# A change to a kernel

A Trainium2 kernel in raw Bass. Each change is traced through the code before it is run; then its result is given, and at the end why.

## The inputs

From the reference program:

~~~python
D_MODEL = 1024
BATCH = 1
SEQ = 256
DEPTH = 1
RET_HEADS = 8
RET_DK = 64
RET_DV = 128
RET_CHUNK = 128
ROPE_BASE = 10000.0
SB_HEADS = 8
SB_DH = 64
SB_BLOCK = 128
PEER_HEADS = 8
N_KEYS = 128
N_EXPERTS = N_KEYS * N_KEYS
PEER_TOPK = 16
PEER_DKEY = 256
PEER_CHUNK = 128
EPS = 1e-6
RET_QK = RET_HEADS * RET_DK
RET_V = RET_HEADS * RET_DV
SB_W = SB_HEADS * SB_DH
IN_SIZES = (RET_QK, RET_QK, RET_V, RET_V, SB_W, SB_W, SB_W, D_MODEL, D_MODEL)
IN_WIDTH = sum(IN_SIZES)
DEPTH_2 = 2
CHUNK = 64
N_MIXERS = 2
N_A_LAYERS = (DEPTH_2 + 1) // 2
N_B_LAYERS = DEPTH_2 // 2
SGU_CHUNK = 2 * CHUNK
SGU_HALF = D_MODEL
SGU_GROUPS = 16
SGU_GROUP_DIM = SGU_HALF // SGU_GROUPS
RWKV_HEAD_DIM = 64
RWKV_HEADS = D_MODEL // RWKV_HEAD_DIM
DECAY_LORA = 64
AAA_LORA = 64
GATE_LORA = 160
GN_EPS = 64e-5
N_SHIFT_MIX = 6
FFN_DIM = 2816
CONV_WIDTH = 3
RMS_EPS = 1e-6
_drawn_inputs = setup_inputs
def setup_inputs(seed=0):
    out = dict(first_inputs(seed))
    for name, value in second_inputs(seed + 1).items():
        if name != "x":
            out[name + "_2"] = value
    return out
def setup_inputs(seed=0):
    import zlib
    import numpy as np
    out = dict(_drawn_inputs(seed))
    spreads = {}
    factors = {'ret_k_norm': 2.995,
     'ret_group_norm': 2.78,
     'sb_q_norm': 3.978,
     'sb_k_norm': 4.257,
     'sgu_b_in_2': 3.666,
     'sgu_g_v_2': 5.213,
     'rwkv_w1_2': 8.0,
     'rwkv_w2_2': 8.0,
     'rwkv_a0_2': 3.331,
     'rwkv_a1_2': 8.0,
     'rwkv_a2_2': 8.0,
     'rwkv_k_k_2': 3.266,
     'rwkv_ln_w_2': 3.01,
     'rwkv_ln_b_2': 7.784,
     'ffn_conv_b_2': 3.216}
    for name, (base, spread) in spreads.items():
        noise = np.random.default_rng([zlib.crc32(name.encode()), seed]).standard_normal(out[name].shape)
        drawn = base * np.exp(spread * noise) if base else spread * noise
        out[name] = __import__('jax').numpy.asarray(drawn.astype(out[name].dtype))
    for name, factor in factors.items():
        out[name] = (out[name] * factor).astype(out[name].dtype)
    return out
~~~

## The kernel

This version passes the check below. Parts that the changes do not touch are left out, as marked.

~~~python
import numpy as np
import concourse.bass as bass
from concourse import mybir
P = 128
D = 1024
KT = D // P
SEQ = 256
TC = SEQ // P
HEADS = 8
DK = 64
DV = 128
N_KEYS = 128
# ... lines 13 to 16 left out
RCH = 64
NRC = SEQ // RCH
PAIRS = 8
# ... lines 20 to 30 left out
RQ, RK, RV, SQ, SK, SV, RG, GA, GB = 0, 512, 1024, 2048, 2560, 3072, 3584, 4608, 5632
# ... lines 32 to 51 left out
RAW_SLOTS = 5
# ... lines 53 to 55 left out
UNIT_AT = {}
_at = 0
for _n, _w in UNIT_PARTS:
    UNIT_AT[_n] = _at
    _at += _w
N_UNITS = _at
# ... lines 62 to 64 left out
IN_RING = {}
# ... lines 66 to 68 left out
SLOT_OF = [n % RAW_SLOTS if n < UNIT_AT["LORA1"] else (n - UNIT_AT["LORA1"]) % RAW_SLOTS for n in range(N_UNITS)]
# ... lines 70 to 72 left out
SPARSE = 64
DENSE = SEQ - SPARSE
PARTS = P // SPARSE
PICKED = SLOTS // PARTS
# ... lines 77 to 95 left out
class Steps:
    def __init__(self, eng, sem):
        self.eng, self.sem, self.n = eng, sem, 0
    def mark(self, ins):
        ins.then_inc(self.sem, 1)
        self.n += 1
    def sync(self):
        self.eng.wait_ge(self.sem, self.n)
# ... lines 104 to 106 left out
def build(nc, d_x, d_const, d_param, d_rows, d_ring, d_k12, d_u, d_v, d_up, d_down, d_brow, d_final, d_out, upto=99):
    plan = BankPlan()
    sems = {}
    def S(name):
        if name not in sems:
            sems[name] = nc.alloc_semaphore(name)
        return sems[name]
# ... lines 114 to 130 left out
    X = keep("X", [TC, D])
    XN = keep("XN", [TC, D])
    XN_AT = at - TC * D
    XT = keep("XT", [KT, SEQ])
    XT_AT = at - KT * SEQ
# ... lines 136 to 138 left out
    stat = keep("stat", [512])
    EXTRA_AT = at
# ... lines 141 to 153 left out
    def C(name):
        a, w = CONST_AT[name]
        return const[:, a:a + w]
# ... lines 157 to 284 left out
    mx_gate = view("mx_gate", XN_AT, [KT, SEQ])
# ... lines 286 to 289 left out
    rT, kT, kkT = (r_k_a[:, i, :, :] for i in range(3))
    sgT, aaT, gT = unit("sgT", 9), unit("aaT", 6), unit("gT", 7)
# ... lines 292 to 294 left out
    ssT, kfT, rateT = unit("ssT", 8), kT, bonusT
    clT = view("clT", DECAY_AT, [KT, SEQ])
    starts = view("starts", BROW_AT, [KT * SEQ])
    decT = clT
    incT = view("incT", XT_AT, [KT, SEQ])
    one_less_ka = stat[:, 360:360 + KT]
    lora = view("lora", EXTRA_AT, [4, SEQ])
# ... lines 302 to 313 left out
    m_ex, m_y, m_x2, m_y2, m_x4, m_y4 = ([by_head(f"{n}{e}", w[i]) for e, w in enumerate(lane_at)] for i, n in enumerate(("m_ex", "m_y", "m_x2", "m_y2", "m_x4", "m_y4")))
# ... lines 315 to 328 left out
    late_shifts = [by_head(f"shift{c}", w) for c, w in ((1, XT_AT + 1536), (2, SG_AT + 1536), (3, MASKS_AT))]
    assert MASKS_AT + 512 <= CONST_W
    shift = [vst[:, 0, :, :]] + [t[:, :, :] for t in late_shifts]
    dec_end = stat[:, 256:256 + 32].rearrange("p (m c) -> p m c", m=PAIRS)
# ... lines 333 to 338 stand in the diff
        return lambda r, p: t[r, p, :]
    def part_of(t, i):
        return lambda r, p: t[r, p, i, :]
    def hi_tile(h):
        late = {UNIT_AT["WO"] + 1: unit_hi[1], UNIT_AT["WO"] + 2: unit_hi[0], UNIT_AT["WO"] + 3: last_hi}
        return late.get(SPLIT_UNITS[h], unit_hi[h % HI_SLOTS])
    banks = nc.alloc_psum_tensor("bank", [P, 8 * 512], F32)
# ... lines 346 to 351 left out
    drained = [S(f"bank{b}_drained") for b in range(8)]
    raw_loaded = [S(f"raw{i}_loaded") for i in range(RAW_SLOTS)]
    release = {}
# ... lines 355 to 361 stand in the diff
        b, _, fills = plan.at[name]
        eng.wait_ge(filled[b], fills)
        return PS[b]
    def wait_drained(eng, name):
        b, k, _ = plan.at[name]
        eng.wait_ge(drained[b], k + 1)
    def drain(name, ins):
        ins.then_inc(drained[plan.at[name][0]], 1)
    def norm_ss(i, c, j):
        return stat[:, 4 * i + 2 * c + j:4 * i + 2 * c + j + 1]
    def norm_sd(i, c):
        return stat[:, 28 + 2 * i + c:29 + 2 * i + c]
    def norm_rs(i, c):
        return stat[:, 42 + 2 * i + c:43 + 2 * i + c]
    def eps_of_token(c):
        return stat[:, 488 + c:489 + c]
    def wait_rs(eng, i):
        eng.wait_ge(S("rs_ready"), 2 * i + 2)
# ... lines 380 to 387 left out
    def wait_x(eng, i, c, j):
        if i == 0:
            eng.wait_ge(S(f"x{c}_loaded"), 16)
        elif i % 2:
            wait_drained(eng, ({1: "wo", 3: "so", 5: "wo2"}[i], j, c))
        else:
            eng.wait_ge(S("experts_added" if i == 2 else "ffn_added"), {2: 0, 4: 0, 6: 4}[i] + 2 * c + j + 1)
# ... lines 395 to 401 left out
    def wait_x_hi(eng, i, b, k=None):
        n = 4 if i in split_by_token else 2
        turn = turn_order.get(i, range(4)).index(b)
        eng.wait_ge(S("x_hi_ready"), split_before[i] + n * turn + (n if k is None else k % n + 1))
    def wait_x_lo(eng, i, b):
        if i in (1, 2):
            eng.wait_ge(S("x_lo_ready"), 4 * i - 3 + b)
        else:
            wait_drained(eng, ("xt", i, b))
# ... lines 411 to 417 left out
    with nc.Block() as block:
        @block.tensor
        def _(pe):
            mm = nc.tensor.matmul
            def fill(name, fills=1):
                b, k, _ = plan.take(name, fills)
                if k:
                    pe.wait_ge(drained[b], k)
                return PS[b]
            def full(name, ins):
                ins.then_inc(filled[plan.at[name][0]], 1)
            def release_when_filled(n, name):
                b, _, fills = plan.at[name]
                release[n] = (filled[b], fills)
# ... lines 432 to 461 left out
            def rows_first(name, n, x_hi_, x_lo_, i, groups):
                outs = [fill((name, 0, c)) for c in range(TC)]
# ... lines 464 to 500 left out
            def rows(name, n, j, x_hi_, x_lo_, halves=2, arrived=None, tokens_last=False, between=None):
                outs = [fill((name, j, c)) for c in range(TC)]
# ... lines 503 to 557 left out
            def first_cols(name, n, x_hi_, x_lo_, i):
                units = [parts(n + b, KT) for b in range(2)]
                outs = [fill((name, b)) for b in range(2)]
# ... lines 561 to 825 left out
            for place in whole_tile[0:3]:
                output(N_KEYS // ROWS_RING - 1, ROWS_RING - 1, [place], last=True).then_inc(S("first_rows_summed"), 1)
# ... lines 828 to 973 left out
            def second_products(b):
                outs = [fill((name, b)) for name in ("w2", "a2")]
# ... lines 976 to 983 left out
            wait_loaded(pe, UNIT_AT["LORA2"])
# ... lines 985 to 988 left out
            release_when_filled(UNIT_AT["LORA2"], ("a2", 3))
            for b in range(4):
# ... lines 991 to 994 left out
                if b == 0:
                    pe.wait_ge(S("masks_loaded"), 16)
                    for n in range(4):
                        pe.wait_ge(S("kk_sq_ready"), n + 1)
                        o = fill(("kn", n))
# ... lines 1000 to 1014 stand in the diff
            for j in range(2):
# ... lines 1016 to 1032 stand in the diff
                    for par in range(2):
                        r = head(par)
                        start = first and (closed or i == 0)
                        ends[par] = mm(o[r, i * width:(i + 1) * width], lhs(r, p), rhs(r, p), start=start, stop=last, skip_group_check=not closed)
                return ends
            def products(name, lhs, rhs):
                full_by_heads(name, add_products(fill(name, 2), lhs, rhs))
            def wide_products(name, lhs, rhs):
                for b in range(2):
                    full_by_heads(name + (b,), add_products(fill(name + (b,), 2), lhs, rhs, range(4 * b, 4 * b + 4), 2 * DK))
            ident_of = lambda r, p: ident[r, r]
            r_and_a = lambda c: lambda r, p: r_k_a[r, 0:3:2, p, c * RCH:(c + 1) * RCH]
            a_of, r_of, b_of, k_of = (lambda c, t=t: of_chunk(t, c) for t in (kkT, rT, aaT, kfT))
# ... lines 1046 to 1100 left out
            def step_rhs(c):
# ... lines 1102 to 1104 left out
                ends = add_products(o, ak_of(c), v_of(c), closed=False, last=c == 0)
                if c:
                    made(c - 1, "ds")
                    ends = add_products(o, a_of(c), by_pair(st[c % 2]), closed=False, first=False)
# ... lines 1109 to 1112 left out
            def step_add(c):
                made(c, "kt", "bt")
                o = fill(("ds", c), 2)
                add_products(o, kt_of(c), v_of(c), closed=False, last=False)
                made(c, "u")
                full_by_heads(("ds", c), add_products(o, bt_of(c), by_pair(u8), closed=False, first=False))
            def step_out_state(c):
                add_products(fill(("y_", c), 2), r_of(c), by_pair(st[c % 2]), closed=False, last=False)
            def step_out(c, state=True):
                if c == 0:
                    fill(("y_", c), 2)
                elif state:
                    step_out_state(c)
                o = PS[plan.at[("y_", c)][0]]
                add_products(o, rk_of(c), v_of(c), closed=False, first=c == 0, last=False)
                made(c, "u")
                full_by_heads(("y_", c), add_products(o, rb_of(c), by_pair(u8), closed=False, first=False))
            pe.wait_ge(S("chunks_ready"), 1)
            plan.hold([])
# ... lines 1132 to 1137 stand in the diff
            by_token(1)
            for c in first:
                fourths(c, c)
            for c in first:
# ... lines 1142 to 1148 left out
            for c in first:
                blocks_of_32(c, c)
            k_with_both(2)
            for c in first:
# ... lines 1153 to 1158 stand in the diff
            x_of_chunk(c)
            pe.wait_ge(S("vst_loaded"), 16 * 8)
            step_rhs(0)
            by_token(2)
# ... lines 1163 to 1187 left out
            def turned(th):
# ... lines 1189 to 1191 left out
                for b in range(2):
                    o = fill(("yt", th, b), 2)
                    ends = [None, None]
# ... lines 1195 to 1235 left out
        def _(sp):
            def load(n, free=False, after=None):
                if BEFORE[n] is not None and not free:
                    wait_released(sp, BEFORE[n])
                raw, src = unit_raw[SLOT_OF[n]], d_ring[IN_RING[n]]
                if n == UNIT_AT["LORA1"]:
                    for i in range(2):
                        sp.dma_start(lora1[:, 0, :, i, :], src[:, 512 * i:512 * i + 512].rearrange("p (k n) -> p k n", k=KT)).then_inc(raw_loaded[SLOT_OF[n]], 16)
# ... lines 1244 to 1249 stand in the diff
                            wait_filled(sp, after[i])
                        w = slice(512 * i, 512 * i + 512)
                        sp.dma_start(raw[:, w], src[:, w]).then_inc(raw_loaded[SLOT_OF[n]], 16)
                else:
                    sp.dma_start(raw[:, :], src).then_inc(raw_loaded[SLOT_OF[n]], 16)
# ... lines 1255 to 1257 left out
            sp.dma_start(unit_raw[0][:, 1024:], d_ring[IN_RING[0]][:, 1024:]).then_inc(raw_loaded[0], 16)
# ... lines 1259 to 1265 left out
            last = {1: UNIT_AT["BRET"], 2: UNIT_AT["WQ"]}.get(upto, UNIT_AT["SV"])
# ... lines 1267 to 1351 left out
            if upto >= 7:
# ... lines 1353 to 1364 left out
                for c in range(NRC):
                    for par in range(2):
                        src = vtok[RCH * (c % 2):RCH * (c % 2) + RCH, c // 2, :].rearrange("p (m q v) -> p m q v", m=PAIRS, q=2)[:, :, par, :]
                        sp.dma_start(vst[RCH * par:RCH * par + RCH, c, :, :], src).then_inc(S("vst_loaded"), 16)
# ... lines 1369 to 1393 left out
        def _(act):
# ... lines 1395 to 1412 left out
            def rs_row_copied(i):
                o = wait_filled(act, ("rs_row", i))
                drain(("rs_row", i), A(rs_row, o[:, 0:SEQ], ACT.Copy))
# ... lines 1416 to 1422 left out
            def norm_split(i, gain, banks=range(4)):
                hi = xu_hi if i in (1, 3, 5) else x_hi
                for b in banks:
                    o = wait_filled(act, ("xt", i, b))
                    for k, w, part in turned_parts(i, b, o):
                        A(hi[:, k, w], part, ACT.Copy, scale=col(gain, k)).then_inc(S("x_hi_ready"), 1)
            made = [0]
            def units_ahead(last):
                while made[0] <= last:
# ... lines 1432 to 1439 left out
                    A(hi_tile(h)[:, :], unit_raw[SLOT_OF[n]][:, :], ACT.Copy).then_inc(S("unit_hi_ready"), 1)
            def copy(name, dst, scale=1.0):
                o = wait_filled(act, name)
                drain(name, A(dst, o[:, :], ACT.Copy, scale=scale))
# ... lines 1444 to 1449 left out
            A(unit_hi[0][:, 1024:], unit_raw[0][:, 1024:], ACT.Copy).then_inc(S("unit_hi_ready"), 1)
# ... lines 1451 to 1457 left out
            def gated(j):
                for c in range(TC):
                    o = wait_filled(act, ("proj", j, c))
                    drain(("proj", j, c), A(proj[:, c, j * 512:(j + 1) * 512], o[:, :], ACT.Silu if j < 9 else ACT.Sigmoid, scale=norm_rs(0, c)))
            def rows_squared(p):
                for n in range(2):
# ... lines 1464 to 1466 left out
                    for c in range(TC):
                        at_ = 400 + 2 * h + c
                        A(ret_junk[:, 2 * n + c, :], o[:, c * DV:(c + 1) * DV], ACT.Square, accum_out=stat[:, at_:at_ + 1]).then_inc(S("ret_squared"), 1)
                act.wait_ge(S("ret_squared"), 4 * p + 4)
                w = slice(416 + 4 * p, 420 + 4 * p)
                A(stat[:, w], stat[:, 400 + 4 * p:404 + 4 * p], ACT.Sqrt, scale=1.0 / DV, bias=eps).then_inc(S("ret_sd"), 1)
            def retention_hi(b):
                hi_of(("rt", b), ret_hi[:, 2 * b:2 * b + 2, :], ("ret_group_norm", 2 * b))
            for j in range(N_WIN):
# ... lines 1476 to 1504 left out
                if upto >= 2 and j in (0, 1, 4, 5):
                    act.wait_ge(S("qk_ms"), s + 1)
                    for c in range(TC):
                        a, z = 16 * s + HEADS * c, 16 * s + HEADS * (c + 1)
                        A(stat[:, 128 + a:128 + z], stat[:, 64 + a:64 + z], ACT.Sqrt, scale=1.0 / DK, bias=eps_of_token(c)).then_inc(S("qk_sd"), 1)
# ... lines 1510 to 1546 left out
            def rows_hi_of(i, q):
                act.wait_ge(S(f"u{q}_loaded"), i * 16 + 16)
                A(rows_hi[q % 2][:, :], rows_raw[q][:, :], ACT.Copy).then_inc(S("u_hi_ready"), 1)
# ... lines 1550 to 1558 left out
            def hidden_lo_part(t, q):
                act.wait_ge(S("hidden_filled"), t + 1)
                A(hidden_lo[:, :], PS[q % 4][:, 0:SEQ], ACT.Copy).then_inc(S("hidden_lo_ready"), 1)
# ... lines 1562 to 1582 left out
            def half_round(i, first=False):
                for q in range(ROWS_RING):
# ... lines 1585 to 1590 left out
                    A(rows_hi[q % 2][:, :], rows_raw[q][:, :], ACT.Copy).then_inc(S("u_hi_ready"), 1)
# ... lines 1592 to 1600 left out
            def activations_hi(t, p):
                A(a_hi[p % 2][:, :, :], table[:, bass.ds(t, 2), 0:DENSE], ACT.Copy).then_inc(S("a_hi_ready"), 1)
                A(a_lo[p % 2][:, :, DENSE:], table[:, bass.ds(t, 2), P:DENSE], ACT.Copy).then_inc(S("a_hi_ready"), 1)
            def output_round(i, first=False, last=False):
                for q in range(ROWS_RING):
# ... lines 1606 to 1611 left out
                    A(rows_hi[q % 2][:, :], rows_raw[q][:, :], ACT.Copy).then_inc(S("v_hi_ready"), 1)
# ... lines 1613 to 1654 left out
            for c in range(TC):
                A(sq_junk[:, c, :], vv[:, c, :], ACT.Square, accum_out=stat[:, 432 + c:433 + c]).then_inc(S("vv_ss"), 1)
            act.wait_ge(S("ms_ready"), 1)
            A(stat[:, 434:436], stat[:, 434:436], ACT.Sqrt).then_inc(S("sd_ready"), 1)
            units_ahead(UNIT_AT["SU"] + 3)
            def u_gelu(b):
# ... lines 1661 to 1663 left out
                drain(("su", b), t)
# ... lines 1665 to 1667 left out
            for b in range(4):
# ... lines 1669 to 1673 left out
                A(y_hi[:, 2 * b:2 * b + 2, :], PS[plan.at[("sp", b)][0]][:, :], ACT.Copy).then_inc(S("y_hi_ready"), 1)
# ... lines 1675 to 1678 left out
            def feed_forward(l):
# ... lines 1680 to 1682 left out
                def hi_up(n, s, turn, half=None):
                    for v in range(2) if half is None else (half,):
                        act.wait_ge(S(f"up{s}{v}_loaded"), turn + (before[s] + 16))
                        A(whole(up_hi[s][v]), whole(up_raw[l][s][v]), ACT.Copy).then_inc(S(f"up_hi{v}_ready"), 1)
                def hi_down(n, s, turn):
                    act.wait_ge(S(f"down{s}_loaded"), turn + (before[s] + 16))
                    A(whole(down_hi[s]), whole(down_raw[s]), ACT.Copy).then_inc(S("down_hi_ready"), 1)
                def block_(n, s, first):
                    if not first:
                        act.wait_ge(S("h_raw_ready"), n + (base_ - 1))
                    for j in range(4):
                        act.wait_ge(S("up_filled"), n * 4 + (4 * base_ + j + 1))
                        A(acc[:, s, j, :], PS[j][:, 0:SEQ], ACT.Copy).then_inc(S("tap2_ready"), 1)
# ... lines 1696 to 1701 left out
                    A(whole(h_hi[s]), whole(h_raw[s]), ACT.Copy).then_inc(S("h_hi_ready"), 1)
# ... lines 1703 to 1733 left out
            for b in range(4):
                o = wait_filled(act, ("xt", 4, b))
                A(XT[:, 2 * b:2 * b + 2, :], o[:, :].rearrange("p (m t) -> p m t", m=2), ACT.Copy).then_inc(S("xt_copied"), 1)
            def mix_hi_of(name):
                _, x, _ = mixes[MIX.index(name)]
                for k in range(KT):
                    act.wait_ge(S("mix_ready"), KT * MIX.index(name) + k + 1)
                    A(splits[name][0][:, k, :], x[:, k, :], ACT.Copy, scale=col("norm_mix1", k)).then_inc(S("mx_hi_ready"), 1)
# ... lines 1742 to 1745 left out
            drain(("lora1",), A(lora[64:128, 0, :], o[64:128, 0:SEQ], ACT.Copy))
            units_ahead(UNIT_AT["K"] + 2)
            for b in range(4):
# ... lines 1749 to 1753 left out
                for name, dst, bias in (("w2", sgT, "w0"), ("a2", aaT, "a0")):
# ... lines 1755 to 1757 left out
                    drain((name, b), t)
# ... lines 1759 to 1777 left out
            g1 = unit_raw[SLOT_OF[UNIT_AT["GATE1"]]]
            for k in range(KT):
                w = g1[:, k * 160:(k + 1) * 160]
                t = A(w, w, ACT.Copy, scale=col("norm_mix1", k))
# ... lines 1782 to 1791 left out
            units_ahead(UNIT_AT["V"])
            copy(("r", 2), rT[:, 4:6, :])
            units_ahead(UNIT_AT["V"] + 1)
            copy(("r", 3), rT[:, 6:8, :])
# ... lines 1796 to 1803 stand in the diff
            A(sgT[:, :, :], sgT[:, :, :], ACT.Exp, scale=DECAY_SCALE).then_inc(S("exp_ready"), 1)
            A(decT[:, :, :], clT[:, :, :], ACT.Exp, scale=DECAY_SCALE).then_inc(S("exp_ready"), 1)
            units_ahead(UNIT_AT["V"] + 3)
            for j in range(2):
                for c in range(TC):
                    copy(("v", j, c), vtok[:, c, j * 512:(j + 1) * 512])
            act.wait_ge(S("bonus_ready"), 1)
# ... lines 1811 to 1818 stand in the diff
                    copy((name, c), dst(c))
            lane = lambda c: c % 3
            of = lambda t: lambda c: t[lane(c)][:, :, :]
            kept = lambda t: lambda c: t[c][:, :, :]
            def out_rows(c):
                copy(("y_", c), ys[:, c, :, :])
            def eighths(cs):
                copies(cs, "y8", lambda c: rb_x[c][:, :, 1, :])
            def by_token(c):
                copies([c], "bt", kept(btok))
                copies([c], "kt", kept(ktok))
            def bonus_sums(th):
# ... lines 1831 to 1834 left out
                drain(("bo", th), t)
            by_token(0)
            copies(first, "x2", of(m_x2))
            by_token(1)
            copies(first, "x4", of(m_x4))
            eighths(first)
            copies(first, "mT", of(m_y2))
            copies(first, "nT", of(m_x4))
            for th in range(TC):
                bonus_sums(th)
            last = range(NRC - 1, NRC)
            by_token(2)
            copies(last, "x2", of(m_x2))
            copies(last, "x4", of(m_x4))
            eighths(last)
# ... lines 1850 to 1863 stand in the diff
            units_ahead(UNIT_AT["WO"] + 3)
            def yg_hi_of(th):
                for b in range(2):
                    act.wait_ge(S("yg_ready"), 2 * th + b + 1)
                    o = PS[plan.at[("yt", th, b)][0]]
                    A(yg_hi[:, 4 * b:4 * b + 4, th * P:(th + 1) * P], o[:, :].rearrange("p (j t) -> p j t", j=4), ACT.Copy).then_inc(S("yg_hi_ready"), 1)
            yg_hi_of(0)
            rows_deviation(2)
# ... lines 1872 to 1874 left out
            rows_deviation(NRC - 1)
# ... lines 1876 to 1881 left out
        def _(ve):
# ... lines 1883 to 1932 left out
            def lo_of(name, dst, hi, gain=None):
                o = wait_filled(ve, name)
                ve.wait_ge(S("turned_hi"), hi_made[name])
                for m in range(2):
                    src = o[:, m * SEQ:(m + 1) * SEQ]
# ... lines 1938 to 1942 left out
                drain(name, t)
            def norm_split(i, gain, x_lo_, banks=None):
                hi = xu_hi if i in (1, 3, 5) else x_hi
                for b in banks or turn_order.get(i, range(4)):
# ... lines 1947 to 1952 left out
                    else:
                        drain(("xt", i, b), t)
            def copy(name, dst):
                o = wait_filled(ve, name)
                drain(name, V.tensor_copy(dst, o[:, :]))
            def add_rows(name):
                def add(c, j):
                    o = wait_filled(ve, (name, j, c))
                    x = X[:, c, j * 512:(j + 1) * 512]
                    drain((name, j, c), V.tensor_tensor(x, o[:, :], x, ALU.add))
# ... lines 1963 to 1973 left out
            def head_norm(s):
# ... lines 1975 to 1987 left out
                if s >= 2:
                    for c in range(TC):
                        drain(("proj", j, c), V.tensor_tensor(y[c], x[c], gain, ALU.mult))
# ... lines 1991 to 2010 left out
                for c in range(TC):
                    drain(("proj", j, c), V.tensor_tensor(y[c][:, :, second], part(c, 1), x[c][:, :, second], ALU.add))
# ... lines 2013 to 2018 left out
            def decayed(h):
# ... lines 2020 to 2023 left out
                drain(("rs", h), V.tensor_tensor(PT[:, h % 2, SEQ:384], o[:, SEQ:384], decay[:, h, 0:P], ALU.mult))
            def stick_logits(half):
                if half:
                    ve.wait_ge(S("stick_w_ready"), half)
                for h in range(4):
# ... lines 2029 to 2032 left out
                    drain(("zs", 4 * half + h), V.tensor_scalar(Z[:, h, P:2 * P], o[:, P:2 * P], DK ** -0.5, None, ALU.mult))
# ... lines 2034 to 2040 left out
            def stick_weights(half):
                for h in range(4):
                    o = wait_filled(ve, ("cum", 4 * half + h))
                    drain(("cum", 4 * half + h), V.tensor_tensor(Z[:, h, :], Z[:, h, :], o[:, 0:384], ALU.subtract))
                wait_drained(ve, ("cum", 4 * half + 3))
                V.tensor_copy(stat[:, 480:481], C("ones")[:, 0:1]).then_inc(S("stick_log_ready"), 1)
# ... lines 2047 to 2058 left out
            def scaled_and_gated(p):
                ve.wait_ge(S("ret_sd"), p + 1)
                step(V.reciprocal(stat[:, 448 + 4 * p:452 + 4 * p], stat[:, 416 + 4 * p:420 + 4 * p]))
                for h in (2 * p, 2 * p + 1):
# ... lines 2063 to 2068 left out
                    drain(("ry", h), t)
# ... lines 2070 to 2101 left out
            for j in range(2):
                for c in range(TC):
                    wait_drained(ve, ("proj", 9 + j, c))
                    o = wait_filled(ve, ("ya", j, c))
                    drain(("ya", j, c), V.tensor_tensor(half_rows(c, j), o[:, :], gates(GA, c, j), ALU.mult))
            for j in range(2):
                for c in range(TC):
# ... lines 2109 to 2112 left out
                    drain(("yb", j, c), V.tensor_tensor(half_rows(c, j), o[:, :], half_rows(c, j), ALU.add))
# ... lines 2114 to 2126 left out
            for b in range(4):
# ... lines 2128 to 2133 left out
                drain(("xt", 1, b), t)
# ... lines 2135 to 2195 left out
            for c in range(TC):
# ... lines 2197 to 2200 left out
                V.tensor_tensor(g4, g4, bc(stat[:, 464:472].unsqueeze(2), [HEADS, TOPK]), ALU.mult).then_inc(S("pick_ready"), 1)
            ve.wait_ge(S("pick_ready"), TC)
            for part in range(PARTS):
                of, slots = slice(part * SPARSE, (part + 1) * SPARSE), slice(part * PICKED, (part + 1) * PICKED)
# ... lines 2205 to 2209 left out
            for part in range(PARTS):
                of, slots = slice(part * SPARSE, (part + 1) * SPARSE), slice(part * PICKED, (part + 1) * PICKED)
                step.mark(V.tensor_copy(picked_gate[of, :], pick[P - SPARSE:P, 2, 1, slots]))
            V.tensor_scalar(picked_place[:, :], picked_h, float(SPARSE), picked_lane, ALU.mult, ALU.add).then_inc(S("pick_ready"), 1)
            for c in range(TC):
# ... lines 2215 to 2217 left out
                drain(("pk", c), V.tensor_copy(pickT[2][:, c * P:(c + 1) * P], o[:, 2 * P:3 * P]))
# ... lines 2219 to 2222 left out
            step(V.tensor_copy(ones_bank[:, :], bc(C("ones")[:, 0:1], [512])))
            def one_hots(n):
                V.tensor_tensor(onehot1[:, :, :], bc(iota_bank[:, 0:N_KEYS].unsqueeze(1), [4, N_KEYS]),
                                bc(pickT[0][:, bass.ds(n * 4, 4)].unsqueeze(2), [4, N_KEYS]), ALU.is_equal)
                of = lambda j, q: pickT[j][:, bass.ds(n * 4 + q, 1)]
# ... lines 2228 to 2295 left out
            def add_rows_of_experts(c, h):
                last = c == TC - 1 and h == 1
                ve.wait_ge(*((S("rows_used"), N_KEYS) if last else (S("first_rows_summed"), 2 * c + h + 1)))
# ... lines 2299 to 2305 left out
            def add_open_banks(sem, turn, ready, count):
                def add(c, h):
                    last = c == TC - 1 and h == 1
                    ve.wait_ge(*((S(ready), count) if last else (S("first_rows_summed"), 3 * turn + 2 * c + h + 1)))
# ... lines 2310 to 2325 left out
            def rows_biased(j):
                for c in range(TC):
                    o = wait_filled(ve, ("sv", j, c))
                    drain(("sv", j, c), V.scalar_tensor_tensor(vv[:, c, j * 512:(j + 1) * 512], o[:, :], norm_rs(2, c), b_v[:, j * 512:(j + 1) * 512], ALU.mult, ALU.add))
            rows_biased(0)
            for b in range(4):
# ... lines 2332 to 2334 left out
                drain(("xt", 2, b), t)
# ... lines 2336 to 2338 left out
            V.tensor_tensor(ws[:, :, :], unit_raw[SLOT_OF[UNIT_AT["WS"]]][:, :].rearrange("p (g t) -> p g t", g=16), bc(C("up_to").unsqueeze(1), [16, P]), ALU.mult).then_inc(S("ws_ready"), 1)
            ve.wait_ge(S("vv_ss"), 2)
            V.tensor_scalar(stat[:, 434:436], stat[:, 432:434], 1.0 / D, EPS, ALU.mult, ALU.add).then_inc(S("ms_ready"), 1)
            ve.wait_ge(S("sd_ready"), 1)
            step(V.reciprocal(stat[:, 436:438], stat[:, 434:436]))
            for c in range(TC):
                V.tensor_scalar(vv[:, c, :], vv[:, c, :], stat[:, 436 + c:437 + c], None, ALU.mult).then_inc(S("vv_ready"), 1)
            def y_lo_of(b):
                ve.wait_ge(S("y_hi_ready"), b + 1)
                drain(("sp", b), V.tensor_tensor(y_lo[:, 2 * b:2 * b + 2, :], PS[plan.at[("sp", b)][0]][:, :],
# ... lines 2349 to 2439 left out
            mixed("V")
            for b in range(4):
                ve.wait_ge(S("mix_ready"), KT * len(mixes))
# ... lines 2443 to 2449 stand in the diff
            ve.wait_ge(S("cl_ready"), 1)
            V.tensor_tensor(sgT[:, :, :], clT[:, :, :], sgT[:, :, :], ALU.subtract).then_inc(S("cl_before_ready"), 1)
            by_bank = lambda b: wait_filled(ve, ("kn", b))[:, :].rearrange("p (m t) -> p m t", m=2)
# ... lines 2453 to 2456 left out
            V.tensor_tensor(kfT[:, :, :], kT[:, :, :], rateT[:, :, :], ALU.mult).then_inc(S("kf_ready"), 1)
# ... lines 2458 to 2461 left out
            for b in range(4):
                step.mark(V.tensor_tensor(by_bank(b), two(kkT, b), by_bank(b), ALU.mult))
            step.sync()
            ve.wait_ge(S("exp_ready"), 3)
            for b in range(4):
                step.mark(V.scalar_tensor_tensor(two(kkT, b), by_bank(b), -1.0, two(sgT, b), ALU.mult, ALU.mult))
            step.sync()
            for b in range(4):
                step.mark(V.tensor_tensor(by_bank(b), two(aaT, b), by_bank(b), ALU.mult))
# ... lines 2471 to 2485 stand in the diff
                o = wait_filled(ve, (name, c))
                drain((name, c), V.tensor_copy(dst[:, :, :], eight(o)))
            def step_state(c):
# ... lines 2489 to 2491 left out
                drain(("ds", c), V.tensor_tensor(st[(c + 1) % 2][:, :, :], o, bc(dec_end[:, :, c:c + 1], [PAIRS, DK]), ALU.mult))
            each = lambda a, c: stat[:, a + PAIRS * c:a + PAIRS * (c + 1)]
# ... lines 2494 to 2496 left out
                V.tensor_scalar(each(64, c), each(64, c), 1.0 / DK, None, ALU.mult).then_inc(S("rows_mean_ready"), 1)
# ... lines 2498 to 2501 left out
            def rows_squares(c):
                rows_variance(c, (S("rows_squared"), c + 1))
            def rows_scaled(c):
                ve.wait_ge(S("sd_ready"), c + 3)
                step(V.reciprocal(each(96, c), each(128, c)))
                ve.wait_ge(S("rows_shift_ready"), (3, 1, 2, 4)[c])
                if c < NRC - 1:
                    ve.wait_ge(S("rows_weighted"), c + 1)
                y = ys[:, c, :, :]
                if c == NRC - 1:
                    o = eight(PS[plan.at[("y_", c)][0]])
                    step(V.tensor_tensor(o, o, bc(each(96, c).unsqueeze(2), [PAIRS, DK]), ALU.mult))
                    drain(("y_", c), V.tensor_tensor(y, o, shift[c], ALU.add))
                else:
                    step(V.tensor_tensor(y, y, bc(each(96, c).unsqueeze(2), [PAIRS, DK]), ALU.mult))
                    V.tensor_tensor(y, y, shift[c], ALU.add).then_inc(S("ys_ready"), 1)
            def masked_pairs(c, name, dst, masks, across=None):
                for b in range(2):
# ... lines 2520 to 2526 left out
                    drain((name, c, b), t)
# ... lines 2528 to 2532 left out
            def power_turned(c, name, src, dst):
                wait_drained(ve, (name, c))
                V.transpose(dst[lane(c)][:, :, :], src[lane(c)][:, :, :]).then_inc(S("turned"), 1)
# ... lines 2536 to 2544 left out
            def summed(c, name, after=None):
# ... lines 2546 to 2549 left out
                drain((name, c), V.tensor_tensor(r, eight(o), r, ALU.add))
# ... lines 2551 to 2582 left out
            summed(c, "r3", "r2")
            summed(c, "r4", "r3")
            blocks_turned(c)
            step_copy(1, "rhs", rhs8)
# ... lines 2587 to 2600 stand in the diff
            rows_squares(1)
            step_copy(c, "rhs", rhs8)
            rows_scaled(1)
            step_copy(c, "u", u8)
            rows_mean(2)
            def yg_of(th):
                for b in range(2):
                    o = wait_filled(ve, ("yt", th, b))[:, :].rearrange("p (j t) -> p j t", j=4)
                    V.tensor_tensor(o, o, gT[:, 4 * b:4 * b + 4, th * P:(th + 1) * P], ALU.mult).then_inc(S("yg_ready"), 1)
            def yg_lo_of(th):
                for b in range(2):
                    ve.wait_ge(S("yg_hi_ready"), 2 * th + b + 1)
# ... lines 2613 to 2620 stand in the diff
            ve.wait_ge(S("rows_mean_ready"), c + 1)
            V.scalar_tensor_tensor(o, bc(each(64, c).unsqueeze(2), [PAIRS, DK]), -1.0 / DK, o, ALU.mult, ALU.add).then_inc(S("rows_mean_ready"), 1)
            yg_lo_of(0)
            rows_squares(2)
            rows_variance(c, (S("last_squared"), 1))
            step.mark(V.tensor_tensor(o, o, ln_w[:, :, :], ALU.mult))
            rows_scaled(2)
            step.sync()
            rows_scaled(c)
# ... lines 2630 to 2637 left out
        def _(g):
# ... lines 2639 to 2750 left out
            for j, mu in enumerate((1, 4)):
                step.mark(TT(lora_mix[:, :, j], col("mu", 8 * mu, KT), gain, ALU.mult))
            step.sync()
            wait_loaded(g, UNIT_AT["LORA1"])
# ... lines 2755 to 2761 stand in the diff
            g.wait_ge(S("compact_ready"), len(compact))
            for par in range(2):
                half = DK // 2
                step(nc.gpsimd.memset(eu16_c[DK * par:DK * par + half, half:DK], 0.0))
            step(nc.gpsimd.memset(starts[:, :], 1.0))
            nc.gpsimd.memset(starts[:, :].rearrange("p (n t) -> p n t", t=RCH)[:, :, 0:1], 0.0).then_inc(S("zeroed"), 1)
            norm_done(4)
            units_lo(UNIT_AT["WO"])
# ... lines 2770 to 2772 left out
            nc.gpsimd.tensor_tensor(bonusT[:, :, :], rT[:, :, :], kfT[:, :, :], ALU.mult).then_inc(S("bonus_ready"), 1)
# ... lines 2774 to 2816 left out
def _constants():
# ... lines 2818 to 2835 left out
    same = r // RCH == q // RCH
# ... lines 2837 to 2910 left out
~~~

## The check

Each version is built for the chip and then run in the instruction-level simulator with its race detector on. The run must end, and the outputs must be finite and agree with the reference within bounds. A version can fail by a data race, a semaphore race, a deadlock, NaN or inf, wrong values, a read of memory that it has not written, or a refusal by the build. The simulator fills memory that was never written with NaN and refuses most reads of bytes that still belong to an earlier tile.

## Change 1, to the kernel above

~~~diff
--- before.py
+++ after.py
@@ -333,6 +333,8 @@
     bonus = stat[:, 320:320 + 32].rearrange("p (c m) -> p c m", c=NRC)
     def head(par):
         return slice(DK * par, DK * par + DK)
+    def last_ranks(c):
+        return slice(DK * c, DK * c + 32)
     def of_chunk(t, c):
         return lambda r, p: t[r, p, c * RCH:(c + 1) * RCH]
     def by_pair(t):
@@ -355,7 +357,7 @@
     hi_made = {}
     def wait_loaded(eng, n):
         same = [m for m in range(n + 1) if SLOT_OF[m] == SLOT_OF[n]]
-        eng.wait_ge(raw_loaded[SLOT_OF[n]], 16 * sum(2 if m in (UNIT_AT["LORA1"], UNIT_AT["LORA2"]) else 4 if m >= UNIT_AT["WO"] else 1 for m in same))
+        eng.wait_ge(raw_loaded[SLOT_OF[n]], 16 * sum(2 if m in (UNIT_AT["LORA1"], UNIT_AT["LORA2"]) else 3 if m == UNIT_AT["GATE2"] else 4 if m >= UNIT_AT["WO"] else 1 for m in same))
     def wait_released(eng, n):
         eng.wait_ge(*release[n])
     def wait_filled(eng, name):
@@ -1000,15 +1002,20 @@
                         full(("kn", n), mm(o[:, :], C("head_ones"), ssT[:, 2 * n:2 * n + 2, :], start=True, stop=True))
                     plan.hold([("kn", n) for n in range(4)])
                     plan.next = plan.at[("xt", 4, 0)][0]
+            def full_by_heads(name, last):
+                for t in last:
+                    full(name, t)
             g1 = unit_raw[SLOT_OF[UNIT_AT["GATE1"]]]
             pe.wait_ge(S("gate1_scaled"), 1)
             pe.wait_ge(S("mix_ready"), KT * (MIX.index("G") + 1))
-            o = fill(("lg",))
+            o = fill(("lg",), 2)
             for k in range(KT):
                 mm(o[:, 0:SEQ], g1[:, k * 160:k * 160 + 128], mx_gate[:, k, :], start=k == 0, stop=k == KT - 1)
+            ends = [None, None]
             for k in range(KT):
-                t = mm(o[0:32, SEQ:2 * SEQ], g1[:, k * 160 + 128:(k + 1) * 160], mx_gate[:, k, :], start=k == 0, stop=k == KT - 1)
-            full(("lg",), t)
+                for c in range(TC):
+                    ends[c] = mm(o[last_ranks(c), SEQ:SEQ + P], g1[:, k * 160 + 128:(k + 1) * 160], mx_gate[:, k, c * P:(c + 1) * P], start=k == 0, stop=k == KT - 1)
+            full_by_heads(("lg",), ends)
             release_when_filled(UNIT_AT["GATE1"], ("lg",))
             hi_arrived("V")(KT - 1)
             lo_arrived("V")(KT - 1)
@@ -1016,17 +1023,20 @@
                 rows("v", UNIT_AT["V"] + 2 * j, j, *splits["V"])
             g2 = whole_unit(UNIT_AT["GATE2"])
             wait_drained(pe, ("lg",))
-            for b in range(4):
-                o = fill(("g2", b))
-                for m in range(2):
-                    at_ = (2 * b + m) * P
-                    mm(o[:, m * SEQ:(m + 1) * SEQ], g2[:, at_:at_ + P], lora[:, 2, :], start=True, stop=False)
-                    t = mm(o[:, m * SEQ:(m + 1) * SEQ], g2[:, 1024 + at_:1024 + at_ + P], lora[:, 3, :], start=False, stop=True)
-                full(("g2", b), t)
-            release_when_filled(UNIT_AT["GATE2"], ("g2", 3))
-            def full_by_heads(name, last):
-                for t in last:
-                    full(name, t)
+            for b in range(2):
+                outs = [fill(("g2", c, b)) for c in range(TC)]
+                for m in range(4):
+                    at_ = (4 * b + m) * P
+                    for c in range(TC):
+                        mm(outs[c][:, m * P:(m + 1) * P], g2[:, at_:at_ + P], lora[:, 2, c * P:(c + 1) * P], start=m == 0, stop=False, skip_group_check=True)
+                for m in range(4):
+                    at_ = 1024 + (4 * b + m) * P
+                    for c in range(TC):
+                        r = last_ranks(c)
+                        t = mm(outs[c][:, m * P:(m + 1) * P], g2[r, at_:at_ + P], lora[r, 3, 0:P], start=False, stop=m == 3, skip_group_check=True)
+                        if m == 3:
+                            full(("g2", c, b), t)
+            release_when_filled(UNIT_AT["GATE2"], ("g2", 1, 1))
             def add_products(o, lhs, rhs, ps=range(PAIRS), width=DK, first=True, last=True, closed=True):
                 ends = [None, None]
                 for i, p in enumerate(ps):
@@ -1132,6 +1142,7 @@
             first = range(3)
             for c in first:
                 x_of_chunk(c)
+            pe.wait_ge(S("chunks_ready"), 2)
             by_token(0)
             for c in first:
                 squares(c, c)
@@ -1153,6 +1164,7 @@
                 within_64(c, c)
             for c in first:
                 inverse(c, c)
+            pe.wait_ge(S("bonus_scaled"), 1)
             for th in range(TC):
                 bonus_sums(th)
             c = NRC - 1
@@ -1244,6 +1256,10 @@
                 elif n == UNIT_AT["LORA2"]:
                     for i in range(2):
                         sp.dma_start(raw[DK * i:DK * i + DK, 0:D], src[0:DK, D * i:D * i + D]).then_inc(raw_loaded[SLOT_OF[n]], 16)
+                elif n == UNIT_AT["GATE2"]:
+                    sp.dma_start(raw[:, 0:D], src[:, 0:D]).then_inc(raw_loaded[SLOT_OF[n]], 16)
+                    for c in range(TC):
+                        sp.dma_start(raw[last_ranks(c), D:], src[0:32, D:]).then_inc(raw_loaded[SLOT_OF[n]], 16)
                 elif n >= UNIT_AT["WO"]:
                     for i in range(4):
                         if after:
@@ -1796,8 +1812,9 @@
             units_ahead(UNIT_AT["V"] + 2)
             o = wait_filled(act, ("lg",))
             A(lora[:, 2, :], o[:, 0:SEQ], ACT.Sigmoid)
-            act.wait_ge(S("zeroed"), 1)
-            drain(("lg",), A(lora[0:32, 3, :], o[0:32, SEQ:2 * SEQ], ACT.Sigmoid))
+            for c in range(TC):
+                t = A(lora[last_ranks(c), 3, 0:P], o[last_ranks(c), SEQ:SEQ + P], ACT.Sigmoid)
+            drain(("lg",), t)
             act.wait_ge(S("cl_ready"), 1)
             A(incT[:, :, :], clT[:, :, :], ACT.Exp, scale=-DECAY_SCALE).then_inc(S("exp_ready"), 1)
             act.wait_ge(S("cl_before_ready"), 1)
@@ -1811,8 +1828,10 @@
             for m in range(KT):
                 t = A(bonusT[:, m, :], bonusT[:, m, :], ACT.Copy, scale=col("r_k", m))
             t.then_inc(S("bonus_scaled"), 1)
-            for b in range(4):
-                copy(("g2", b), gT[:, 2 * b:2 * b + 2, :])
+            for b in range(2):
+                for c in range(TC):
+                    o = wait_filled(act, ("g2", c, b))
+                    drain(("g2", c, b), A(gT[:, 4 * b:4 * b + 4, c * P:(c + 1) * P], o[:, :].rearrange("p (m t) -> p m t", m=4), ACT.Copy))
             first = range(3)
             def copies(cs, name, dst):
                 for c in cs:
@@ -1850,14 +1869,14 @@
             out_rows(0)
             units_ahead(UNIT_AT["WO"])
             copies(last, "mT", of(m_y2))
+            copies(last, "nT", of(m_x4))
             def rows_deviation(c):
                 act.wait_ge(S("ms_ready"), c + 2)
                 at_ = 128 + PAIRS * c
                 A(stat[:, at_:at_ + PAIRS], stat[:, at_:at_ + PAIRS], ACT.Sqrt).then_inc(S("sd_ready"), 1)
-            rows_deviation(0)
-            copies(last, "nT", of(m_x4))
             wait_filled(act, ("ds", 1))
             units_ahead(UNIT_AT["WO"] + 1)
+            rows_deviation(0)
             out_rows(1)
             out_rows(2)
             rows_deviation(1)
@@ -2443,7 +2462,7 @@
                 drain(("xt", 4, b), V.tensor_copy(stat[:, 482 + b:483 + b], C("ones")[:, 0:1]))
             for b in range(4):
                 wait_drained(ve, ("w2", b))
-            ve.wait_ge(S("zeroed"), 2)
+            ve.wait_ge(S("zeroed"), 1)
             flat = lambda t: t[:, :, :].rearrange("p m t -> p (m t)")
             V.tensor_tensor_scan(flat(clT), starts[:, :], flat(sgT), 0.0, ALU.mult, ALU.add).then_inc(S("cl_ready"), 1)
             mix_lo_of("V")
@@ -2471,15 +2490,12 @@
             step.sync()
             for b in range(4):
                 drain(("kn", b), V.tensor_tensor(two(aaT, b), by_bank(b), two(incT, b), ALU.mult))
-            step.mark(V.tensor_copy(dec_end, decT[:, :, :].rearrange("p m (c t) -> p m c t", t=RCH)[:, :, :, RCH - 1]))
             for b in range(4):
                 wait_drained(ve, ("kn", b))
             ve.wait_ge(S("bonus_ready"), 1)
-            step.mark(V.tensor_tensor(rT[:, :, :], rT[:, :, :], decT[:, :, :], ALU.mult))
-            step.mark(V.tensor_tensor(kfT[:, :, :], kfT[:, :, :], incT[:, :, :], ALU.mult))
-            step.sync()
-            ve.wait_ge(S("bonus_scaled"), 1)
-            V.tensor_copy(stat[:, 481:482], C("ones")[:, 0:1]).then_inc(S("chunks_ready"), 1)
+            V.tensor_tensor(rT[:, :, :], rT[:, :, :], decT[:, :, :], ALU.mult).then_inc(S("chunks_ready"), 1)
+            V.tensor_tensor(kfT[:, :, :], kfT[:, :, :], incT[:, :, :], ALU.mult).then_inc(S("chunks_ready"), 1)
+            step(V.tensor_copy(dec_end, decT[:, :, :].rearrange("p m (c t) -> p m c t", t=RCH)[:, :, :, RCH - 1]))
             eight = lambda o: o[:, :].rearrange("p (m v) -> p m v", m=PAIRS)
             lane = lambda c: c % 3
             def step_copy(c, name, dst):
@@ -2587,14 +2603,14 @@
             rows_mean(0)
             k_with_both(c)
             step_copy(1, "u", u8)
-            rows_squares(0)
             ve.wait_ge(S("ln_loaded"), 32)
             step_state(1)
             summed(c, "w", "r4")
             blocks_turned(c, "w")
-            rows_scaled(0)
+            rows_squares(0)
             step_copy(2, "rhs", rhs8)
             summed(c, "tt", "w")
+            rows_scaled(0)
             step_copy(2, "u", u8)
             rows_mean(1)
             step_state(2)
@@ -2613,8 +2629,9 @@
                     w = (slice(None), slice(4 * b, 4 * b + 4), slice(th * P, (th + 1) * P))
                     o = PS[plan.at[("yt", th, b)][0]][:, :].rearrange("p (j t) -> p j t", j=4)
                     drain(("yt", th, b), V.tensor_tensor(yg_lo[w], o, yg_hi[w].bitcast(F32), ALU.subtract))
-            for b in range(4):
-                wait_drained(ve, ("g2", b))
+            for b in range(2):
+                for half in range(TC):
+                    wait_drained(ve, ("g2", half, b))
             o = eight(wait_filled(ve, ("y_", c)))
             V.tensor_reduce(each(64, c), o, AX, ALU.add).then_inc(S("rows_mean_ready"), 1)
             yg_of(0)
@@ -2755,7 +2772,6 @@
             TT(lora1[:, 1, :, :, :], lora1[:, 0, :, :, :], bc(lora_mix.unsqueeze(3), [KT, 2, DK]), ALU.mult).then_inc(S("lora1_scaled"), 1)
             g.wait_ge(S("lora1_scaled"), 1)
             TT(lora1[:, 0, :, :, :], lora1[:, 0, :, :, :], bc(gain.unsqueeze(2).unsqueeze(3), [KT, 2, DK]), ALU.mult).then_inc(S("lora1_scaled"), 1)
-            nc.gpsimd.memset(lora[:, 3, :], 0.0).then_inc(S("zeroed"), 1)
             g.wait_ge(S("masks_loaded"), 16)
             for dst, name in compact:
                 nc.gpsimd.tensor_tensor(dst, C(name)[:, 0:DK], C(name)[:, DK:P], ALU.add).then_inc(S("compact_ready"), 1)
~~~

### Trace

1. Hunks in order.
 - `last_ranks(c)`: partitions 0:32 and 64:96.
 - `wait_loaded`: GATE2 counts three DMAs.
 - PE "lg": 2 fills; the last 32 ranks split by token half over two partition groups. `full_by_heads` is moved up.
 - PE "g2": names become `("g2", c, b)`, with K=32 second products.
 - PE waits: `chunks_ready` 2 before `by_token(0)`, `bonus_scaled` 1 before `bonus_sums`.
 - SP: GATE2 arrives as three DMAs.
 - ACT: two small sigmoids without the `zeroed` wait, new g2 copies, `rows_deviation(0)` later and "nT" earlier.
 - DVE: `zeroed` 1; `chunks_ready` raised by the rT and kfT products; `dec_end` copied afterwards; `rows_squares(0)` and `rows_scaled(0)` later; waits on new g2 names.
 - GpSimd: memset of `lora[:, 3, :]` removed.

2. GATE2 load. `raw[:, 0:D]` covers 128 rows. `raw[0:32, D:]` and `raw[64:96, D:]` both take `src[0:32, D:]`. That is three increments of 16, and `wait_loaded` adds 16*3 for this unit. Rows 32:64 and 96:128 of the second half are not loaded. The only printed reads of that half are `g2[r, at_:at_ + P]` with r = 0:32 or 64:96, so unloaded bytes are not used. The release becomes `("g2", 1, 1)`, the last fill of the loop.

3. The "lg" bank. The first group writes columns 0:256 on all partitions and stops at k=7. Then at k=0, c=0 starts on partitions 0:32, columns 256:384, and c=1 starts on 64:96. PSUM notes in the Trainium skill say a start clears bits per bank and 32-partition quadrant, and only bits. Quadrants 0 and 2 differ, so c=1 does not reset c=0, and the finished columns 0:256 keep their data. At k=1..7 each accumulates on its own bits. Both use K=128 and differ in column tile, which may share a bank. Two open groups go without `skip_group_check`; their partitions are disjoint, though the check itself is not printed.

4. Fill count of "lg". `fill(("lg",), 2)` pairs with two `full` calls, one per entry of `ends`, both on PE. Matmuls complete in program order, so a value of 2 covers the first group too. `release_when_filled` and `wait_filled` read the same `fills`. `full_by_heads` is now defined before its first use and its later users still see it.

5. Sigmoids. ACT reads `o[last_ranks(c), SEQ:SEQ + P]` and writes `lora[last_ranks(c), 3, 0:P]`, same start partitions 0 and 64. Both are written by PE first. The drain sits on the last of the three ACT instructions on a strict FIFO engine, and PE has `wait_drained(pe, ("lg",))` before g2. Does anything still need the zero rows? The second product reads only r and columns 0:P, exactly what was written. Older users of that lora slice lie in left-out lines; ACT's write follows `wait_filled(act, ("lg",))`, which follows `mix_ready` and `gate1_scaled`, and the neighbouring `lora[:, 2, :]` was written with that order only.

6. "g2" by hand. b=0: outs are two banks. m=0 has start=True in each, clearing the bank's bits; columns 0:128 are set. m=1..3 without start find clear bits and overwrite columns 128:512. In the second loop, m=0 c=0 adds g2[0:32] x lora[0:32, 3, 0:128] into bank c=0, and c=1 adds g2[64:96] x lora[64:96, 3, 0:128] into bank c=1. Does this put two row tiles in one bank? Row tile 0 writes only outs[0] and row tile 64 only outs[1]. The earlier writes use all rows, so they conflict with the small tiles' row groups and do not form a concurrent pair. No collision. b=1, m=3: at_ = 7*128 = 896, and 1024+896+128 = 2048, the end of the row.

7. Stop flags: only m==3 stops, with `skip_group_check=True`. The PSUM page calls last_mm without effect, so columns 0:384 are complete numerically. One `full` per bank matches the default fill count 1.

8. ACT copy: `gT[:, 4b:4b+4, cP:(c+1)P]` from `(m t)` with m=4 puts block m in tile 4b+m for token half c, which agrees with at_. Drain order (0,0),(1,0),(0,1),(1,1) matches fill order. DVE waits on all four new names before `yg_of`.

9. `zeroed`. Printed increments before: lora memset, then starts. Now one, from the last `starts` memset, preceded by `step` on the full memset. DVE waits for 1. ACT's wait is gone. No printed wait asks for 2.

10. `chunks_ready`. The rT product raises 1, kfT raises 2, in order on DVE. PE at 1 runs `x_of_chunk`: its body is left out; names indicate `r_and_a` and `b_of`. kkT was synced by `step.sync()`, and aaT by the `wait_drained(ve, ("kn", b))` loop before. k is first needed by `by_token`, behind wait 2. `plan.hold([])` frees kn banks, all drained before value 1.

11. `bonus_scaled`. PE formerly inherited it through DVE; now it waits directly before `bonus_sums`. ACT raises it before its g2 copies, needing `bonus_ready` from GpSimd, which needs kf and r and, earlier on its queue, `unit_hi_ready` for the V units, which ACT raises before it waits for `bonus_ready`. There is no cycle. Could DVE's masks overwrite something ACT or PE still reads? `masked_pairs` works on PE's x products, later on PE's queue than v and g2, so PE's operand reads are finished. GpSimd's read of rT and kfT is covered by `ve.wait_ge(S("bonus_ready"), 1)`.

12. `dec_end` now reads decT after value 2 has been raised. Who could overwrite DECAY_AT? DVE's later writes follow `step(...)`, which waits. ACT's first writes are `copies([c], "bt", kept(btok))` and "kt", which follow PE's wait for 2 and not this copy. If btok[0] or ktok[0] lie at DECAY_AT, that is an unordered write. Their placement is in left-out lines, so this stays an open risk rather than a finding. The reader `step_state` is on DVE after the sync.

13. Late reorder. DVE: u(1), `step_state(1)` (needs ds 1), w, `rows_squares(0)`, rhs(2), tt, `rows_scaled(0)` (needs sd_ready 3), u(2). ACT: mT, nT, wait ds 1, WO+1 hi tile, `rows_deviation(0)`, `out_rows(1)`. ds 1 needs u(1), which DVE copies earlier. nT now needs nothing from `rows_squares(0)`. ms_ready for chunk 0 comes before DVE waits for sd_ready, so that pair has no cycle. A cycle would need PE's w or tt to wait on the bank of y_ 1, drained by ACT after `rows_deviation(0)`. w precedes `rows_squares(0)` on DVE, and reaching that bank takes a turn round eight banks; the PE order is left out, but nothing printed shows it. Increment order of ms_ready and sd_ready remains chunk 0, then 1.

14. Weighing. No printed line yields a fault. The riskiest new access is the late read of decT for `dec_end`; DVE's own reuse is closed by `step(V.tensor_copy(dec_end, ...))`, ACT's depends on unseen placement. The split products close on disjoint quadrants and on one row tile per bank. The forecast is a pass, with a race on DECAY_AT the main alternative and a deadlock in the reordered tail next.

Verdict before the run: it passes the check (chance of passing: 77 in 100).

### Result

The version passed the check. It also gave the right result on a Trainium2 chip.

## Why change 1 passed

A near version failed with a data race:

~~~text
PsumBankConflict: PSUM bank conflict (core 0): DVE READ(bank) and the earlier PE WRITE(bank) both use PSUM bank 1, partitions 0-31, and nothing orders them: the earlier instruction is PE instruction #8883 and engine DVE is only synchronized with PE instructions through #8846.
Prior Instruction I-7328 :  PE Matmult out=[dt.float32@bank_set+640:[[4096, 64], [1, 64]]] in=[dt.float32@const_49_set:[[3712, 64], [1, 64]], dt.float32@const_49_set+448:[[3712, 64], [1, 64]]] start_tensor_calc=True stop_tensor_calc=True tile_size=(64, 64) tile_position=(0, 0) 
[cut]
~~~

From that version to this one:

~~~diff
--- before.py
+++ after.py
@@ -2631,6 +2631,6 @@
                     drain(("yt", th, b), V.tensor_tensor(yg_lo[w], o, yg_hi[w].bitcast(F32), ALU.subtract))
             for b in range(2):
-                for c in range(TC):
-                    wait_drained(ve, ("g2", c, b))
+                for half in range(TC):
+                    wait_drained(ve, ("g2", half, b))
             o = eight(wait_filled(ve, ("y_", c)))
             V.tensor_reduce(each(64, c), o, AX, ALU.add).then_inc(S("rows_mean_ready"), 1)
~~~

The place that could most easily have broken is a Python name. In the DVE block the printed lines after the `("g2", ...)` waits use `c` for the last chunk: `o = eight(wait_filled(ve, ("y_", c)))`, then `rows_variance(c, ...)` and `rows_scaled(c)`. The assignment of `c` on DVE is in left-out lines, but `rows_scaled` treats `c == NRC - 1` as the case that works in the bank, so `c` must be 3 here. The new wait loop runs over token halves, and `for half in range(TC):` leaves `c` alone.

The near version wrote `for c in range(TC):`, so `c` was 1 after the loop. `wait_filled` then waited for the fill of `("y_", 1)`, which had long been reached, and returned that name's bank. ACT had drained it through `out_rows(1)`, so PE could fill it again. The message reports a DVE read of bank 1 with nothing ordering it after a PE write: DVE is synchronized with PE only through #8846, while the write is #8883. The printed part of the message does not name the DVE instruction; the likely one is the `V.tensor_reduce` on `o`.

The rule that decides the case comes from the code: a loop variable in the block's own scope rebinds a name that later lines use as a bank key.

The trace in hindsight. The forecast was right, but no step closed the deciding risk. Step 8 says "DVE waits on all four new names before `yg_of`", which is true, yet it does not ask what the loop does to `c`, used on the very next line. Steps 3 (the group check), 10 (the body of `x_of_chunk`), 12 (placement at DECAY_AT) and 13 (PE order) rested on what is not printed. The pass settles those doubts for the simulator: no refusal, race or deadlock. The chip gave the right result as well, which does not show every order there.

To carry over. When a change adds a loop to straight-line builder code, check whether its variable rebinds a name that later lines in the same scope still use, above all one that selects a bank or a semaphore value.
